# A change to a kernel

A Trainium2 kernel in Tile. Each change is traced through the code before it is run; then its result is given, and at the end why.

## The inputs

From the reference program:

~~~python
D_MODEL = 2048
BATCH = 1
SEQ = 512
DEPTH = 1
CTX_LEN = 256
GRID_W = 64
MIX_WIDTH = D_MODEL
MLSTM_HEAD_DIM = 128
MLSTM_HEADS = (MIX_WIDTH // 2) // MLSTM_HEAD_DIM
MLSTM_WIDTH = MLSTM_HEADS * MLSTM_HEAD_DIM
MLSTM_CHUNK = 128
DIFF_V_DIM = 128
DIFF_QK_DIM = DIFF_V_DIM // 2
DIFF_HEADS = (MIX_WIDTH - MLSTM_WIDTH) // DIFF_V_DIM
DIFF_WIDTH = DIFF_HEADS * DIFF_V_DIM
ROPE_FREQS = DIFF_QK_DIM // 4
ROPE_BASE = 10000.0
Q_BLOCK = 128
D_FF = 5632
CONV_W = 3
N_MOD = 6
EPS = 1e-6
OFF_MQ = 0
OFF_MK = MLSTM_WIDTH
OFF_MV = 2 * MLSTM_WIDTH
OFF_MO = 3 * MLSTM_WIDTH
OFF_MG = 4 * MLSTM_WIDTH
OFF_DQ = OFF_MG + 4 * MLSTM_HEADS
OFF_DK = OFF_DQ + DIFF_HEADS * 2 * DIFF_QK_DIM
OFF_DV = OFF_DK + DIFF_HEADS * 2 * DIFF_QK_DIM
IN_COLS = OFF_DV + DIFF_WIDTH
kernel_name = "hybrid_mlstm_diffattn_convffn_dit_block"
~~~

The reference program's inputs, by name, type and shape:

~~~text
x: float32 [1, 512, 2048]
c: float32 [1, 2048]
ctx: float32 [1, 256, 2048]
c_ctx: float32 [2048]
w_mod: float32 [1, 2048, 12288]
b_mod: float32 [1, 12288]
g_pre_mix: float32 [1, 2048]
g_post_mix: float32 [1, 2048]
w_in: float32 [1, 2048, 7200]
b_gate: float32 [1, 4, 8]
conv_qk_w: float32 [1, 3, 2048]
conv_qk_b: float32 [1, 2048]
g_mlstm: float32 [1, 1024]
lambda_q1: float32 [1, 64]
lambda_k1: float32 [1, 64]
lambda_q2: float32 [1, 64]
lambda_k2: float32 [1, 64]
g_diff: float32 [1, 128]
w_out: float32 [1, 2048, 2048]
g_pre_ffn: float32 [1, 2048]
g_post_ffn: float32 [1, 2048]
w_up: float32 [1, 2048, 11264]
conv_ffn_w: float32 [1, 3, 11264]
conv_ffn_b: float32 [1, 11264]
w_down: float32 [1, 5632, 2048]
~~~

## The kernel

This version passes the check below. Parts that the changes do not touch are left out, as marked.

~~~python
from contextlib import ExitStack
import concourse.bass as bass
import concourse.tile as tile
from concourse import mybir
F32 = mybir.dt.float32
F32R = mybir.dt.float32r
AF = mybir.ActivationFunctionType
ALU = mybir.AluOpType
AX = mybir.AxisListType
PSUM = bass.MemoryType.PSUM
DRAM = bass.MemoryType.DRAM
P = 128
D = 2048
KT = 16
TL = 512
TC = 256
TA = TL + TC
NH = 8
# ... lines 19 to 22 left out
QS = 64 ** -0.5
KS = 128 ** -0.5
MQ, MK, MV, MO, DQ, DK, DV = 0, 8, 16, 24, 32, 40, 48
MG = 56
# ... lines 27 to 29 left out
MIXG = [[0, 1, 2, 3], [8, 9, 10, 11], [4, 5, 12, 13], [6, 7, 14, 15]]
# ... lines 31 to 36 left out
    return out, off
COLS, NCOLS = _cols([
    ("c2", 32), ("bA", 32), ("gpm", 16),
    ("bg", 1), ("cqk", 64), ("gml", 8), ("gdf", 1), ("cff", 88 * 4), ("lam", 256),
])
# ... lines 42 to 50 stand in the diff
        his, los = [], []
        if act:
            bh, bl = self.act("wact"), self.act("wact")
        for j in range(n // 512):
            if j % 2 == 0:
                w = min(1024, n - j * 512)
                raw = self.p_raw.tile([P, 1024], F32, tag="raw", name="raw")
                self.nc.sync.dma_start(raw[:, :w], src[:, j * 512:j * 512 + w])
            if act:
                hi, lo = bh[:, j, :], bl[:, j, :]
            else:
                hi = self.p_w.tile([P, 512], F32R, tag="whi", name="whi")
                lo = self.p_w.tile([P, 512], F32R, tag="wlo", name="wlo")
# ... lines 64 to 68 left out
            return his[p][:, q:q + w], los[p][:, q:q + w]
        return get
    def act(self, name):
        return self.p_act.tile([P, 4, 512], F32R, tag="act", name=name)
    def split(self, hi, lo, src):
# ... lines 74 to 80 stand in the diff
    def setup(self, ctx):
        nc, tc, I = self.nc, self.tc, self.I
        e = ctx.enter_context
        self.p_c = e(tc.tile_pool(name="const", bufs=1))
        self.p_slot = e(tc.tile_pool(name="slots", bufs=30))
        self.p_act = e(tc.tile_pool(name="acts", bufs=8))
        self.p_raw = e(tc.tile_pool(name="raw", bufs=3))
        self.p_w = e(tc.tile_pool(name="w", bufs=4))
        self.p_s = e(tc.tile_pool(name="small", bufs=2))
        self.ps_mm = e(tc.tile_pool(name="ps_mm", bufs=2, space=PSUM))
        self.ps_cx = e(tc.tile_pool(name="ps_cx", bufs=1, space=PSUM))
        self.ps_big = e(tc.tile_pool(name="ps_big", bufs=1, space=PSUM))
        self.ps_sm = e(tc.tile_pool(name="ps_sm", bufs=3, space=PSUM))
        self.dram = e(tc.tile_pool(name="scr", bufs=1, space=DRAM))
# ... lines 95 to 98 left out
        self.ident = self.T("ident")
        self.ones = self.T("ones")
        self.mhalf = self.p_c.tile([P, 8], F32, name="mhalf")
        nc.vector.memset(self.mhalf, -0.5)
    def C(self, n):
        a, b = COLS[n]
        return self.cols[:, a:b]
    def T(self, n):
        a, b = TABS[n]
        return self.tabs[:, a:b]
# ... lines 109 to 112 left out
    def rms_bcast(self, xs, w, name):
        nc = self.nc
        def tmp(n):
            return self.p_st.tile([P, 512], F32, tag=n, name=name + n, bufs=2 if n in ("rsq", "rrb") else 1)
        acc = tmp("racc")
        for k in range(KT):
            if k == 0:
                nc.scalar.activation(acc[:, :w], xs[0], AF.Square)
            else:
                sq = tmp("rsq")
                nc.scalar.activation(sq[:, :w], xs[k], AF.Square)
                nc.vector.tensor_tensor(acc[:, :w], acc[:, :w], sq[:, :w], ALU.add)
# ... lines 125 to 157 stand in the diff
                                self.C("gpm")[:, kt:kt + 1], ALU.add, ALU.mult)
    def modulate_in(self, kt, which, x, rb, w, hi, lo):
        nc = self.nc
        s = self.modc[:, kt, 2 + which:3 + which]
        sh = self.modc[:, kt, which:which + 1]
        nc.vector.tensor_tensor(x, x, rb[:, :w], ALU.mult)
        nc.scalar.activation(hi, x, AF.Identity, bias=sh, scale=s)
        nc.vector.tensor_scalar(x, x, s, sh, ALU.mult, ALU.add)
        nc.vector.tensor_tensor(lo, x, hi.bitcast(F32), ALU.subtract)
    def modb_steps(self):
        nc, I = self.nc, self.I
        for q in range(4):
            for cc in range(4):
                acc = self.slot("macc")
                for kg in range(4):
                    for j in range(4):
                        if j % 2 == 0:
                            raw = self.p_raw.tile([P, 1024], F32, tag="raw", name="raw")
                            nc.sync.dma_start(raw, I["wmB"][q, cc, kg, :, j * 512:(j + 2) * 512])
                        kc = kg * 4 + j
                        c = self.c1[:, kc:kc + 1]
                        r = raw[:, j % 2 * 512:(j % 2 + 1) * 512]
                        if kc == 0:
                            nc.vector.tensor_scalar(acc, r, c, None, ALU.mult)
                        else:
# ... lines 183 to 200 stand in the diff
        self.modc = pc.tile([P, KT, 4], F32, name="modc_sb")
        self.bA1 = pc.tile([P, KT], F32, name="bA1")
        self.c1 = pc.tile([P, KT], F32, name="c1")
# ... lines 204 to 210 stand in the diff
        nc.scalar.activation(l2, l2, AF.Exp)
        nc.vector.tensor_tensor(self.nlam, l2[:, 1:2], l2[:, 0:1], ALU.subtract)
        nc.vector.tensor_scalar(self.nlam, self.nlam, -LAM_INIT, None, ALU.add)
        self.steps = self.modb_steps()
        self.nstep = 0
        self.mix = [None] * KT
        self.mix_d = self.dram.tile([KT, P, TL], F32, name="mix_d")
# ... lines 218 to 253 stand in the diff
            next(self.steps, None)
    def lat_tile(self, m):
        ps, _ = self.proj(m, False)
        self.acc[m] = self.slot("acc")
        self.nc.scalar.copy(self.acc[m], ps)
    def spill(self, ms):
        for m in ms:
            self.nc.gpsimd.dma_start(self.acc_d[m], self.acc.pop(m))
    def startup(self):
        nc, I = self.nc, self.I
        self.csil = self.p_st.tile([P, KT, 32], F32, name="csil", bufs=1)
        c2 = self.C("c2").rearrange("p (k j) -> p k j", j=2)
        th = self.p_st.tile([P, KT, 2], F32, name="cth", bufs=1)
        nc.scalar.activation(th, c2, AF.Tanh, scale=0.5)
# ... lines 268 to 277 left out
        rb = self.rms_bcast(xs, TL, "rx")
        self.ah = [self.act("lhi") for _ in range(4)]
        self.al = [self.act("llo") for _ in range(4)]
        def prep(kt):
            self.mod_a(kt)
            hi, lo = self.hl(kt)
            self.modulate_in(kt, 0, xs[kt], rb, TL, hi, lo)
        for kt in range(KB):
# ... lines 286 to 291 stand in the diff
                    for kt in range((kb + 1) * KB + half * KB // 2, (kb + 1) * KB + (half + 1) * KB // 2):
                        prep(kt)
                for j in range(6):
                    m = FIRST[half * 6 + j]
                    n += 1
                    if n % 5 < 2:
                        ps = self.ps_mm.tile([P, 512], F32, tag="mm", name="mm0")
                    else:
                        ps = self.ps_sm.tile([P, 512], F32, tag="sm", name="mm0")
                    for k2 in range(KB):
                        self.mm3(ps, *get((j * KB + k2) * P, P), *self.hl(kb * KB + k2), k2 == 0, k2 == KB - 1)
                    if kb == 0:
                        self.acc[m] = self.slot("acc")
# ... lines 305 to 322 stand in the diff
    def proj(self, m, with_ctx):
        get = self.load_w(self.I["w1"][m], 2048)
        psl = self.ps_mm.tile([P, 512], F32, tag="mm", name="mm")
        psc = None
        if with_ctx:
            psc = self.ps_cx.tile([P, 512], F32, tag="cx", name="cx")[:, :TC]
# ... lines 329 to 338 stand in the diff
        nc = self.nc
        pa = self.p_at1
        self.cos = self.slot("cos")
        self.sin = self.slot("sin")
# ... lines 343 to 345 left out
        c = self.C("cqk").rearrange("p (a b) -> p a b", b=4)
        nc.vector.tensor_scalar(self.cw[:, 0:8, :], c[:, 0:8, :], 0.5, None, ALU.mult)
        nc.vector.tensor_scalar(self.cw[:, 8:16, :], c[:, 8:16, :], 0.5 * KS, None, ALU.mult)
        self.gml = pa.tile([P, 8], F32, name="gml")
# ... lines 350 to 367 stand in the diff
                nc.vector.tensor_copy(dst[0:8, 0:TC], gc[r:r + 8, :])
                nc.vector.tensor_copy(dst[0:8, TC:TA], gl[r:r + 8, :])
                nc.vector.tensor_copy(dst[32:40, 0:TL], gl[r + 32:r + 40, :])
                nc.vector.tensor_copy(dst[32:40, TL:TA], gc[r + 32:r + 40, :])
# ... lines 372 to 402 left out
            W_ = F_
# ... lines 404 to 406 left out
            nc.vector.tensor_tensor(v3(S_), v3(I_), bc(ml), ALU.subtract)
            nc.vector.tensor_scalar(S_[0:8, 0:P], S_[0:8, 0:P], dl[0:8, 1:2], None, ALU.add)
            nc.vector.tensor_scalar(S_[32:40, TA - P:TA], S_[32:40, TA - P:TA], dl[32:40, 4:5], None, ALU.add)
            nc.scalar.activation(S_, S_, AF.Exp)
# ... lines 411 to 416 stand in the diff
            self.flcol = pa.tile([P, 6, 2, 8], F32, name="flcol")
# ... lines 418 to 461 stand in the diff
        w = self.cw[:, 8 + h, :]
        self.conv3(k[:, 0:TC], psc, w, TC)
# ... lines 464 to 542 stand in the diff
            po = self.ps_sm.tile([P, 512], F32, tag="sm", name="o")
            js = slice(j * P, (j + 1) * P)
# ... lines 545 to 557 stand in the diff
            nc.vector.reciprocal(den, den)
# ... lines 559 to 572 stand in the diff
        nc.vector.stream_shuffle(t, src, [i ^ 16 for i in range(32)])
# ... lines 574 to 634 stand in the diff
        else:
            self.mix[k] = t
    def junk(self):
        return self.p_s.tile([P, P], F32, tag="junk", name="junk", bufs=1)
    def get_mix(self, k):
        if self.mix[k] is None:
            self.mix[k] = self.slot("mixr")
            self.nc.sync.dma_start(self.mix[k], self.mix_d[k])
        return self.mix[k]
    def nat_unit(self, get, acts, tt, y, cc, first, pool, tag):
        nc = self.nc
        ts = slice(tt * P, (tt + 1) * P)
# ... lines 647 to 652 stand in the diff
        else:
            nc.vector.tensor_tensor(y[tt][cc], ps, y[tt][cc], ALU.add)
    def nat_group(self, wsrc, acts, y, first, pool, tag):
        for cc in range(4):
            get = self.load_w(wsrc(cc), 2048)
            for tt in range(4):
                self.nat_unit(get, acts, tt, y, cc, first, pool, tag)
    def nat_last(self, wsrc, acts, y, pool, tag, n_act, each, post):
        gets = [self.load_w(wsrc(cc), 2048, act=cc < n_act) for cc in range(4)]
        for tt in range(4):
            for cc in range(4):
                self.nat_unit(gets[cc], acts, tt, y, cc, False, pool, tag)
# ... lines 665 to 671 stand in the diff
    def stat(self, ss, cc, t):
        self.nc.scalar.activation(self.junk5(), t, AF.Square, accum_out=ss[:, cc:cc + 1])
    def junk5(self):
        return self.p_x.tile([P, 512], F32, tag="junk5", name="junk5", bufs=2)
    def stat_done(self, ss):
        r = self.p_s.tile([P, 1], F32, tag="rs1", name="rs1")
        self.nc.vector.reduce_sum(r, ss, axis=AX.X)
        self.rstd(r, r, 1, 1.0 / D)
        return r
    def load_row(self, g):
        out = []
        for cc in range(4):
            t = self.p_x.tile([P, 512], F32, tag="row", name="row", bufs=12)
            self.nc.sync.dma_start(t, self.gg_d[g:g + 1, cc * 512:(cc + 1) * 512].broadcast_to([P, 512]))
            out.append(t)
# ... lines 687 to 695 stand in the diff
        def each(tt, cc):
            self.stat(ssy[tt], cc, y[tt][cc])
            nc.vector.tensor_tensor(y[tt][cc], y[tt][cc], rows[0][cc], ALU.mult)
        def post(tt):
# ... lines 700 to 702 left out
            for cc in range(4):
                xn = self.slot("xn")
                cs = slice(cc * 512, (cc + 1) * 512)
                nc.sync.dma_start(xn, I["xn"][tt, :, cs])
                nc.vector.scalar_tensor_tensor(xn, y[tt][cc], r, xn, ALU.mult, ALU.add)
                self.stat(ss, cc, xn)
                nc.gpsimd.dma_start(self.x1_d[tt, :, cs], xn)
                xs.append(xn)
            r2 = self.stat_done(ss)
# ... lines 712 to 728 stand in the diff
            ts = slice(tt * P, (tt + 1) * P)
# ... lines 730 to 736 stand in the diff
        get = self.load_w(self.I["wu"][m], 2048)
        ps = self.ps_mm.tile([P, 512], F32, tag="mm", name="mm")
        for kt in range(KT):
            self.mm3(ps, *get(kt * P, P), *self.hl(kt), kt == 0, kt == KT - 1)
# ... lines 741 to 747 stand in the diff
        self.y = y = [[None] * 4 for _ in range(4)]
        rows = []
        ssy = [self.new_ss() for _ in range(4)]
        def each(tt, cc):
            self.stat(ssy[tt], cc, y[tt][cc])
            nc.vector.tensor_tensor(y[tt][cc], y[tt][cc], rows[cc], ALU.mult)
        def post(tt):
            r = self.stat_done(ssy[tt])
            for cc in range(4):
                x1 = self.slot("x1")
                cs = slice(cc * 512, (cc + 1) * 512)
# ... lines 759 to 787 left out
def kernel(**inputs):
# ... lines 789 to 792 left out
    A = {k: np.asarray(v) for k, v in inputs.items()}
# ... lines 794 to 815 left out
    wo = A["w_out"][0].reshape(KT, P, 4, 512)[np.array(MIXG)]
# ... lines 817 to 830 left out
    bg = np.zeros((P,), f32)
# ... lines 832 to 838 left out
    cf = np.concatenate([A["conv_ffn_w"][0], A["conv_ffn_b"][0][None]], axis=0)
# ... lines 840 to 859 left out
    rope = np.stack([np.tile(np.cos(ang).T, (2, 1)), np.tile((np.sin(ang) * sgn).T, (2, 1))])
    arrays["rope"] = con(rope.astype(f32))
    nc = bacc.Bacc("TRN2", target_bir_lowering=False, num_devices=1)
    I = {}
# ... lines 864 to 871 left out
~~~

## The check

Each version is built for the chip and then run in the instruction-level simulator with its race detector on. The run must end, and the outputs must be finite and agree with the reference within bounds. A version can fail by a data race, a semaphore race, a deadlock, NaN or inf, wrong values, a read of memory that it has not written, or a refusal by the build. The simulator fills memory that was never written with NaN and refuses most reads of bytes that still belong to an earlier tile. Tile gives a tile its slot at its first write; tiles of one tag take their slots in the order in which the code first writes them, while other ready work may be reordered; a deadlock over slots is found when the kernel is built.

## Change 1, to the kernel above

~~~diff
--- before.py
+++ after.py
@@ -42,9 +42,37 @@
 TABS, NTABS = _cols([
     ("ident", 128), ("mf", 128), ("mb", 128), ("ones", 128), ("sel", 2),
 ])
+class Head:
+    pass
 class Prog:
     def __init__(self, tc, I, out):
         self.tc, self.nc, self.I, self.out = tc, tc.nc, I, out
+        self.pin = False
+        self.ntick = 0
+        self.later = []
+        self.queues = ([], [])
+    def mm(self, *a, **k):
+        return self.pe(self.nc.tensor.matmul(*a, **k))
+    def tr(self, out, in_, ident):
+        return self.pe(self.nc.tensor.transpose(out, in_, ident))
+    def pe(self, ins):
+        if self.pin:
+            self.tc.keep_in_program_order(ins)
+        return ins
+    def tick(self):
+        if not self.pin:
+            return
+        self.ntick += 1
+        while self.later and self.later[0][0] <= self.ntick:
+            self.later.pop(0)[1]()
+        q = self.queues[self.ntick % 2]
+        if q and next(q[0], True):
+            q.pop(0)
+    def defer(self, n, fn):
+        if self.pin:
+            self.later.append((self.ntick + n, fn))
+        else:
+            fn()
     def slot(self, name, dt=F32):
         return self.p_slot.tile([P, 512], dt, tag="slot", name=name)
     def load_w(self, src, n, act=False):
@@ -74,7 +102,7 @@
         self.nc.scalar.copy(hi, src)
         self.nc.vector.tensor_tensor(lo, src, hi.bitcast(F32), ALU.subtract)
     def mm3(self, ps, whi, wlo, ahi, alo, start, stop):
-        mm = self.nc.tensor.matmul
+        mm = self.mm
         mm(ps, whi, ahi, start=start, stop=False)
         mm(ps, whi, alo, start=False, stop=False)
         mm(ps, wlo, ahi, start=False, stop=stop)
@@ -125,33 +153,33 @@
         n = w // P
         pss = self.ps_sm.tile([P, 512], F32, tag="sm", name=name + "_ss")
         for j in range(n):
-            nc.tensor.matmul(pss[:, j:j + 1], acc[:, j * P:(j + 1) * P], self.ones[:, 0:1], start=True, stop=True)
+            self.mm(pss[:, j:j + 1], acc[:, j * P:(j + 1) * P], self.ones[:, 0:1], start=True, stop=True)
         r = self.p_s.tile([P, 4], F32, tag="r4", name=name + "_r")
         self.rstd(r[:, :n], pss[:, :n], n, 1.0 / D)
         dg = tmp("rdg")
         for j in range(n):
             nc.vector.tensor_scalar(dg[:, j * P:(j + 1) * P], self.ident, r[:, j:j + 1], None, ALU.mult)
         psb = self.ps_sm.tile([P, 512], F32, tag="sm", name=name + "_b")
-        nc.tensor.matmul(psb[:, :w], self.ones, dg[:, :w], start=True, stop=True)
+        self.mm(psb[:, :w], self.ones, dg[:, :w], start=True, stop=True)
         rb = tmp("rrb")
         nc.scalar.copy(rb[:, :w], psb[:, :w])
         return rb
     def mod_a(self, kt):
         nc, I = self.nc, self.I
         ps = self.ps_big.tile([P, 1024], F32, tag="big", name="mod")
-        for half in range(2):
-            raw = self.p_mr.tile([P, 2048], F32, tag="mraw", name="mraw")
-            nc.sync.dma_start(raw, I["wmA"][kt, :, half * 2048:(half + 1) * 2048])
-            for j in range(8):
-                kc = half * 8 + j
+        for half in range(4):
+            raw = self.p_mr.tile([P, 1024], F32, tag="mraw", name="mraw")
+            nc.sync.dma_start(raw, I["wmA"][kt, :, half * 1024:(half + 1) * 1024])
+            for j in range(4):
+                kc = half * 4 + j
                 q = kc % 4
-                nc.tensor.matmul(ps[32 * q:32 * q + 32, :256], self.csil[:, kc, :], raw[:, j * 256:(j + 1) * 256],
+                self.mm(ps[32 * q:32 * q + 32, :256], self.csil[:, kc, :], raw[:, j * 256:(j + 1) * 256],
                                  start=kc < 4, stop=kc >= 12, skip_group_check=True, tile_position=(0, 32 * q))
         res = self.p_st.tile([P, 256], F32, tag="mres", name="mres")
         nc.scalar.copy(res[:, :256], ps[:, :256])
         pc = self.ps_cx.tile([P, 512], F32, tag="cx", name="modc")
-        nc.tensor.matmul(pc[:, 0:2], res[:, 0:128], self.T("sel"), start=True, stop=True)
-        nc.tensor.matmul(pc[:, 2:4], res[:, 128:256], self.T("sel"), start=True, stop=True)
+        self.mm(pc[:, 0:2], res[:, 0:128], self.T("sel"), start=True, stop=True)
+        self.mm(pc[:, 2:4], res[:, 128:256], self.T("sel"), start=True, stop=True)
         a = self.C("bA")
         nc.vector.tensor_scalar(self.modc[:, kt, 0:2], pc[:, 0:2], a[:, 2 * kt:2 * kt + 1], None, ALU.add)
         nc.vector.tensor_scalar(self.modc[:, kt, 2:4], pc[:, 2:4], self.bA1[:, kt:kt + 1],
@@ -183,18 +211,21 @@
                             nc.vector.scalar_tensor_tensor(acc, r, c, acc, ALU.mult, ALU.add)
                     if kg < 3:
                         yield
-                pc = self.ps_sm.tile([P, 512], F32, tag="sm", name="modr")
-                cs = slice(cc * 512, (cc + 1) * 512)
-                rb = self.slot("rb")
-                nc.gpsimd.dma_start(rb[0:1, :], I["rows"][q:q + 1, cs])
-                nc.tensor.matmul(pc[0:1, :], self.ones[:, 0:1], acc, start=True, stop=True)
-                nc.vector.tensor_tensor(rb[0:1, :], pc[0:1, :], rb[0:1, :], ALU.add)
-                if q != 1:
-                    rg = self.slot("rg")
-                    nc.gpsimd.dma_start(rg[0:1, :], I["rows"][4 + q:5 + q, cs])
-                    nc.vector.scalar_tensor_tensor(rb[0:1, :], rb[0:1, :], 1.0 if q == 2 else 0.0, rg[0:1, :], ALU.add, ALU.mult)
-                nc.gpsimd.dma_start(self.gg_d[q:q + 1, cs], rb[0:1, :])
+                self.defer(12, lambda q=q, cc=cc, acc=acc: self.modb_row(q, cc, acc))
                 yield
+    def modb_row(self, q, cc, acc):
+        nc, I = self.nc, self.I
+        pc = self.ps_sm.tile([P, 512], F32, tag="sm", name="modr")
+        cs = slice(cc * 512, (cc + 1) * 512)
+        rb = self.slot("rb")
+        nc.gpsimd.dma_start(rb[0:1, :], I["rows"][q:q + 1, cs])
+        self.mm(pc[0:1, :], self.ones[:, 0:1], acc, start=True, stop=True)
+        nc.vector.tensor_tensor(rb[0:1, :], pc[0:1, :], rb[0:1, :], ALU.add)
+        if q != 1:
+            rg = self.slot("rg")
+            nc.gpsimd.dma_start(rg[0:1, :], I["rows"][4 + q:5 + q, cs])
+            nc.vector.scalar_tensor_tensor(rb[0:1, :], rb[0:1, :], 1.0 if q == 2 else 0.0, rg[0:1, :], ALU.add, ALU.mult)
+        nc.gpsimd.dma_start(self.gg_d[q:q + 1, cs], rb[0:1, :])
     def phase_in(self):
         nc, I = self.nc, self.I
         pc = self.p_c
@@ -204,7 +235,7 @@
         self.nlam = pc.tile([P, 1], F32, name="nlam")
         self.gg_d = self.dram.tile([4, D], F32, name="gg_d")
         lam = self.C("lam").rearrange("p (a b) -> p a b", b=64)
-        lt = self.p_s.tile([P, 2, 64], F32, tag="lt", name="lt", bufs=1)
+        lt = self.slot("lt")[:, :128].rearrange("p (a b) -> p a b", b=64)
         l2 = self.p_s.tile([P, 2], F32, tag="l2", name="l2")
         nc.vector.tensor_tensor(lt, lam[:, 0::2, :], lam[:, 1::2, :], ALU.mult)
         nc.vector.reduce_sum(l2, lt, axis=AX.X)
@@ -218,36 +249,44 @@
         self.acc_d = self.dram.tile([48, P, TL], F32, name="acc_d")
         self.acc = {}
         with self.tc.tile_pool(name="start", bufs=2) as self.p_st, \
-                self.tc.tile_pool(name="mraw", bufs=3) as self.p_mr:
+                self.tc.tile_pool(name="mraw", bufs=4) as self.p_mr:
             self.startup()
+            self.spill([b + h for h in (1, 2, 3) for b in (MQ, MO, DQ)])
+            self.context()
             for base in (MQ, MO, DQ):
                 self.lat_tile(base + 4)
-            self.spill([b + h for h in (1, 2, 3, 4) for b in (MQ, MO, DQ)])
-            self.context()
+            self.spill([b + 4 for b in (MQ, MO, DQ)])
         with self.tc.tile_pool(name="at1", bufs=1) as self.p_at1, \
                 self.tc.tile_pool(name="cst", bufs=2) as self.p_cst, \
                 self.tc.tile_pool(name="a3", bufs=14) as self.p_a3:
             self.attn_setup()
-            psl, psc = self.proj(MG, True)
-            self.gates(psl, psc)
+            self.pin = True
+            self.gates_in(*self.proj(MG, True))
+            self.queues[0].append(self.gates())
             for h in range(NH):
-                for base in (MQ, MO, DQ):
-                    if h >= 5:
+                if h >= 5:
+                    for base in (MQ, MO, DQ):
                         self.lat_tile(base + h)
-                    elif h >= 1:
+                elif h >= 1:
+                    for base in (MQ, MO, DQ):
                         t = self.slot("accr")
-                        nc.gpsimd.dma_start(t, self.acc_d[base + h])
+                        nc.sync.dma_start(t, self.acc_d[base + h])
                         self.acc[base + h] = t
-                self.mlstm_qko(h)
-                if h % 2 == 0:
+                hd = Head()
+                if 0 < h < 5:
                     self.step(48)
-                self.mlstm_k(h, *self.proj(MK + h, True))
-                self.mlstm_v(h, *self.proj(MV + h, True))
-                self.mlstm_rest(h)
-                self.diff_q(h)
-                self.diff_k(h, *self.proj(DK + h, True))
-                self.diff_v(h, *self.proj(DV + h, True))
-                self.diff_rest(h)
+                self.diff_q(hd, h)
+                self.diff_k(hd, h, *self.proj(DK + h, True))
+                self.diff_v(hd, h, *self.proj(DV + h, True))
+                self.queues[1].append(self.diff_rest(hd, h))
+                self.mlstm_qo(hd, h)
+                self.mlstm_k(hd, h, *self.proj(MK + h, True))
+                self.mlstm_v(hd, h, *self.proj(MV + h, True))
+                self.queues[0].append(self.mlstm_rest(hd, h))
+            self.phase_out_1()
+            while self.queues[0] or self.queues[1] or self.later:
+                self.tick()
+            self.pin = False
     def step(self, limit):
         if self.nstep < limit:
             self.nstep += 1
@@ -286,6 +325,8 @@
             prep(kt)
         n = 0
         for kb in range(NKB):
+            if kb == 4:
+                self.context_stats()
             for half in range(2):
                 get = self.load_w(I["w0"][kb, half], 1536)
                 if kb + 1 < NKB:
@@ -305,18 +346,19 @@
                         nc.scalar.copy(self.acc[m], ps)
                     else:
                         nc.vector.tensor_tensor(self.acc[m], ps, self.acc[m], ALU.add)
+    def context_stats(self):
+        nc, I = self.nc, self.I
+        self.cxs = []
+        for k in range(0, KT, 2):
+            t = self.p_st.tile([P, 512], F32, tag="cT", name="cT", bufs=8)
+            nc.sync.dma_start(t.rearrange("p (k t) -> p k t", k=2), I["cT"][k // 2])
+            self.cxs += [t[:, :TC], t[:, TC:]]
+        self.rbc = self.rms_bcast(self.cxs, TC, "rc")
     def context(self):
-        nc, I = self.nc, self.I
-        cxs = []
-        for k in range(0, KT, 2):
-            t = self.slot("cT")
-            nc.sync.dma_start(t.rearrange("p (k t) -> p k t", k=2), I["cT"][k // 2])
-            cxs += [t[:, :TC], t[:, TC:]]
-        rbc = self.rms_bcast(cxs, TC, "rc")
         self.chl = []
         for kt in range(KT):
             t = self.slot("chl", F32R)
-            self.modulate_in(kt, 1, cxs[kt], rbc, TC, t[:, :TC], t[:, TC:])
+            self.modulate_in(kt, 1, self.cxs[kt], self.rbc, TC, t[:, :TC], t[:, TC:])
             self.chl.append(t)
     def hl(self, kt):
         return self.ah[kt // 4][:, kt % 4, :], self.al[kt // 4][:, kt % 4, :]
@@ -329,10 +371,13 @@
         for g in range(4):
             for kt in range(4 * g, 4 * g + 4):
                 self.mm3(psl, *get(kt * P, P), *self.hl(kt), kt == 0, kt == KT - 1)
+                if kt % 2 == 1:
+                    self.tick()
             if with_ctx:
                 for kt in range(4 * g, 4 * g + 4):
                     c = self.chl[kt]
                     self.mm3(psc, *get(kt * P, P), c[:, :TC], c[:, TC:], kt == 0, kt == KT - 1)
+                self.tick()
         self.step(48)
         return psl, psc
     def attn_setup(self):
@@ -350,18 +395,21 @@
         nc.vector.tensor_scalar(self.gml, self.C("gml"), 0.5, None, ALU.mult)
         self.gdf = pa.tile([P, 1], F32, name="gdf")
         nc.vector.tensor_scalar(self.gdf, self.C("gdf"), 1.0 - LAM_INIT, None, ALU.mult)
-    def gates(self, psl, psc):
+    def gates_in(self, psl, psc):
+        nc = self.nc
+        bg = self.C("bg")
+        self.gl, self.gc = self.slot("g_lat"), self.slot("g_ctx")[:, :TC]
+        nc.scalar.activation(self.gl, psl, AF.Identity, bias=bg)
+        nc.scalar.activation(self.gc, psc, AF.Identity, bias=bg)
+    def gates(self):
         nc = self.nc
         R = 40
-        bg = self.C("bg")
         pg = self.p_s
+        gl, gc = self.gl, self.gc
         if True:
             def g(name):
                 return self.p_a3.tile([R, TA], F32, tag="a3", name=name)
             I_, F_, L_, b_, M_ = g("g_i"), g("g_f"), g("g_l"), g("g_b"), g("g_m")
-            gl, gc = self.slot("g_lat"), self.slot("g_ctx")[:, :TC]
-            nc.scalar.activation(gl, psl, AF.Identity, bias=bg)
-            nc.scalar.activation(gc, psc, AF.Identity, bias=bg)
             nc.vector.memset(I_, 0.0)
             nc.vector.memset(F_, 0.0)
             for dst, r in ((I_, 0), (F_, 64)):
@@ -411,6 +459,18 @@
             nc.scalar.activation(dl, dl, AF.Exp)
             nc.vector.tensor_tensor(b_, b_, M_, ALU.add)
             nc.scalar.activation(b_, b_, AF.Exp, scale=-1.0)
+            self.row_d = self.dram.tile([2, 2, NH, TL], F32, name="row_d")
+            self.dec_d = self.dram.tile([2, NH, 6], F32, name="dec_d")
+            for i, t in enumerate((M_, W_)):
+                nc.gpsimd.dma_start(self.row_d[i, 0], t[0:8, TC:TA])
+                nc.gpsimd.dma_start(self.row_d[i, 1], t[32:40, 0:TL])
+            nc.gpsimd.dma_start(self.dec_d[0], dl[0:8, :])
+            nc.gpsimd.dma_start(self.dec_d[1], dl[32:40, :])
+            self.dec = self.p_at1.tile([P, 2, NH, 6], F32, name="dec")
+            nc.gpsimd.dma_start(self.dec.rearrange("p a b c -> p (a b c)"),
+                                self.dec_d.rearrange("a b c -> (a b c)").unsqueeze(0).broadcast_to([P, 96]))
+            for _ in range(9):
+                yield
             pa = self.p_at1
             self.acol = pa.tile([P, 6, 2, 8], F32, name="acol")
             self.wscol = pa.tile([P, 6, 2, 8], F32, name="wscol")
@@ -418,44 +478,29 @@
             for src, dst in ((I_, self.acol), (S_, self.wscol), (b_, self.flcol)):
                 ps = self.ps_sm.tile([P, 512], F32, tag="sm", name="gt")
                 for j in range(6):
-                    nc.tensor.transpose(ps[:, j * R:(j + 1) * R], src[:, j * P:(j + 1) * P], self.ident[:R, :R])
+                    self.tr(ps[:, j * R:(j + 1) * R], src[:, j * P:(j + 1) * P], self.ident[:R, :R])
                 pv = ps[:, :6 * R].rearrange("p (a b) -> p a b", b=R)
                 for d in range(2):
                     nc.scalar.copy(dst[:, :, d, :], pv[:, :, 32 * d:32 * d + 8])
-            self.row_d = self.dram.tile([2, 2, NH, TL], F32, name="row_d")
-            self.dec_d = self.dram.tile([2, NH, 6], F32, name="dec_d")
-            for i, t in enumerate((M_, W_)):
-                nc.gpsimd.dma_start(self.row_d[i, 0], t[0:8, TC:TA])
-                nc.gpsimd.dma_start(self.row_d[i, 1], t[32:40, 0:TL])
-            nc.gpsimd.dma_start(self.dec_d[0], dl[0:8, :])
-            nc.gpsimd.dma_start(self.dec_d[1], dl[32:40, :])
-            self.dec = pa.tile([P, 2, NH, 6], F32, name="dec")
-            nc.gpsimd.dma_start(self.dec.rearrange("p a b c -> p (a b c)"),
-                                self.dec_d.rearrange("a b c -> (a b c)").unsqueeze(0).broadcast_to([P, 96]))
+                yield
     def conv3(self, dst, src, w, n):
         nc = self.nc
         nc.scalar.activation(dst, src, AF.Identity, bias=w[:, 3:4], scale=w[:, 1:2])
         nc.vector.scalar_tensor_tensor(dst[:, 1:n], src[:, 0:n - 1], w[:, 0:1], dst[:, 1:n], ALU.mult, ALU.add)
         nc.vector.scalar_tensor_tensor(dst[:, 0:n - 1], src[:, 1:n], w[:, 2:3], dst[:, 0:n - 1], ALU.mult, ALU.add)
-    def mlstm_qko(self, h):
+    def mlstm_qo(self, hd, h):
         nc = self.nc
         q = self.slot("q")
         self.conv3(q, self.acc.pop(MQ + h), self.cw[:, h, :], TL)
         th = self.slot("qth")
         nc.scalar.activation(th, q, AF.Tanh)
         nc.vector.scalar_tensor_tensor(q, th, 1.0, q, ALU.add, ALU.mult)
-        self.q = q
+        hd.q = q
         to = self.acc.pop(MO + h)
         nc.scalar.activation(to, to, AF.Tanh, scale=0.5)
         nc.vector.tensor_scalar(to, to, 1.0, self.gml[:, h:h + 1], ALU.add, ALU.mult)
-        self.to = to
-        self.mrow, self.wrow = [], []
-        for d in range(2):
-            for i, lst in ((0, self.mrow), (1, self.wrow)):
-                t = self.slot("row")
-                nc.gpsimd.dma_start(t, self.row_d[i, d, h:h + 1, :].broadcast_to([P, TL]))
-                lst.append(t)
-    def mlstm_k(self, h, psl, psc):
+        hd.to = to
+    def mlstm_k(self, hd, h, psl, psc):
         nc = self.nc
         k = self.p_a3.tile([P, 774], F32, tag="a3", name="k")
         th = self.p_a3.tile([P, 774], F32, tag="a3", name="kth")
@@ -464,79 +509,88 @@
         self.conv3(k[:, TC:TA], psl, w, TL)
         nc.scalar.activation(th[:, :TA], k[:, :TA], AF.Tanh, scale=1.0 / KS)
         nc.vector.scalar_tensor_tensor(k[:, :TA], th[:, :TA], 1.0, k[:, :TA], ALU.add, ALU.mult)
-        self.k = k
-        parts = self.tr6(k, "kt")
-        self.kw = []
-        for d in range(2):
-            t = self.p_a3.tile([P, 774], F32, tag="a3", name="kw")
-            self.kw.append(t[:, :TA].rearrange("p (c d) -> p c d", d=P))
-        for a0, n, pv in parts:
-            for d, a, b, s in ((0, 0, 5, 0), (1, 0, 2, 4), (1, 3, 6, 1)):
-                lo, hi = max(a, a0), min(b, a0 + n)
-                if lo < hi:
-                    nc.vector.tensor_tensor(self.kw[d][:, lo:hi, :], pv[:, lo - a0:hi - a0, :],
-                                            self.wscol[:, s + lo - a:s + hi - a, d, h:h + 1].broadcast_to([P, hi - lo, P]),
-                                            ALU.mult)
+        hd.k = k
     def tr6(self, src, name):
         out = []
         for a, n in ((0, 4), (4, 2)):
             ps = self.ps_sm.tile([P, 512], F32, tag="sm", name=name)
             for j in range(n):
-                self.nc.tensor.transpose(ps[:, j * P:(j + 1) * P], src[:, (a + j) * P:(a + j + 1) * P], self.ident)
+                self.tr(ps[:, j * P:(j + 1) * P], src[:, (a + j) * P:(a + j + 1) * P], self.ident)
             out.append((a, n, ps[:, :n * P].rearrange("p (c d) -> p c d", d=P)))
         return out
-    def v_nat(self, psl, psc, w):
-        nc = self.nc
+    def v_in(self, psl, psc):
         vt = self.p_a3.tile([P, 774], F32, tag="a3", name="vt")
-        nc.scalar.copy(vt[:, 0:TC], psc)
-        nc.scalar.copy(vt[:, TC:TA], psl)
+        self.nc.scalar.copy(vt[:, 0:TC], psc)
+        self.nc.scalar.copy(vt[:, TC:TA], psl)
+        return vt
+    def v_nat(self, vt, w):
         v = self.p_a3.tile([P, 6, 129], F32, tag="a3", name="v")
         for a, n, pv in self.tr6(vt, "vtp"):
-            nc.scalar.copy(v[:, a:a + n, 0:P], pv)
+            self.nc.scalar.copy(v[:, a:a + n, 0:P], pv)
         if w > P:
-            nc.vector.memset(v[:, :, P:P + 1], 1.0)
+            self.nc.vector.memset(v[:, :, P:P + 1], 1.0)
         return v
-    def mlstm_v(self, h, psl, psc):
-        self.v = self.v_nat(psl, psc, 129)
-    def mlstm_rest(self, h):
-        nc = self.nc
-        q, k, v = self.q, self.k, self.v
-        C = []
+    def mlstm_v(self, hd, h, psl, psc):
+        hd.v = self.v_in(psl, psc)
+    def mlstm_rest(self, hd, h):
+        nc = self.nc
+        q, k = hd.q, hd.k
+        mrow, wrow = [], []
         for d in range(2):
-            kw = self.kw[d]
-            c = self.p_cst.tile([P, 4, 129], F32, tag="cst", name="cst")
-            order = (2, 3, 4, 5) if d == 0 else (5, 4, 3, 2)
-            ps = self.ps_sm.tile([P, 512], F32, tag="sm", name="st")
-            nc.tensor.matmul(ps[:, :129], kw[:, 0, :], v[:, 0, :], start=True, stop=False)
-            nc.tensor.matmul(ps[:, :129], kw[:, 1, :], v[:, 1, :], start=False, stop=True)
-            nc.scalar.copy(c[:, 0, :], ps[:, :129])
-            for i in range(3):
-                blk = order[i]
-                col = blk if d == 0 else blk - 2
-                ps = self.ps_sm.tile([P, 512], F32, tag="sm", name="st")
-                nc.tensor.matmul(ps[:, :129], kw[:, blk, :], v[:, blk, :], start=True, stop=True)
-                nc.vector.scalar_tensor_tensor(c[:, i + 1, :], c[:, i, :], self.dec[:, d, h, col:col + 1],
-                                               ps[:, :129], ALU.mult, ALU.add)
-            C.append(c)
-        pss = self.ps_sm.tile([P, 512], F32, tag="sm", name="s")
-        for j in range(4):
-            nc.tensor.matmul(pss[:, j * P:(j + 1) * P], k[:, TC + j * P:TC + (j + 1) * P], q[:, j * P:(j + 1) * P],
-                             start=True, stop=True)
-        pw, qw = [], []
+            for i, lst in ((0, mrow), (1, wrow)):
+                t = self.slot("row")
+                nc.sync.dma_start(t, self.row_d[i, d, h:h + 1, :].broadcast_to([P, TL]))
+                lst.append(t)
         for d in range(2):
-            w = self.mrow[d]
+            w = mrow[d]
             m = self.T("mf") if d == 0 else self.T("mb")
             for j in range(4):
                 col = 2 + j if d == 0 else j
-                nc.vector.scalar_tensor_tensor(w[:, j * P:(j + 1) * P], self.mrow[d][:, j * P:(j + 1) * P],
-                                               self.acol[:, col, d, h:h + 1], m,
-                                               ALU.subtract, ALU.max)
+                nc.vector.scalar_tensor_tensor(w[:, j * P:(j + 1) * P], w[:, j * P:(j + 1) * P],
+                                               self.acol[:, col, d, h:h + 1], m, ALU.subtract, ALU.max)
             nc.scalar.activation(w, w, AF.Exp, scale=-1.0)
-            nc.vector.tensor_tensor(w, pss, w, ALU.mult)
-            pw.append(w)
-            t = self.wrow[d]
-            nc.gpsimd.tensor_tensor(t, q, t, ALU.mult)
-            qw.append(t)
+            nc.gpsimd.tensor_tensor(wrow[d], q, wrow[d], ALU.mult)
+        parts = self.tr6(k, "kt")
+        kw = []
+        for d in range(2):
+            t = self.p_a3.tile([P, 774], F32, tag="a3", name="kw")
+            kw.append(t[:, :TA].rearrange("p (c d) -> p c d", d=P))
+        for a0, n, pv in parts:
+            for d, a, b, s in ((0, 0, 5, 0), (1, 0, 2, 4), (1, 3, 6, 1)):
+                lo, hi = max(a, a0), min(b, a0 + n)
+                if lo < hi:
+                    nc.vector.tensor_tensor(kw[d][:, lo:hi, :], pv[:, lo - a0:hi - a0, :],
+                                            self.wscol[:, s + lo - a:s + hi - a, d, h:h + 1].broadcast_to([P, hi - lo, P]),
+                                            ALU.mult)
+        yield
+        v = self.v_nat(hd.v, 129)
+        yield
+        pss = self.ps_sm.tile([P, 512], F32, tag="sm", name="s")
+        for j in range(4):
+            self.mm(pss[:, j * P:(j + 1) * P], k[:, TC + j * P:TC + (j + 1) * P], q[:, j * P:(j + 1) * P],
+                    start=True, stop=True)
+        for d in range(2):
+            nc.vector.tensor_tensor(mrow[d], pss, mrow[d], ALU.mult)
+        yield
+        C = [self.p_cst.tile([P, 4, 129], F32, tag="cst", name="cst") for _ in range(2)]
+        ps = self.ps_sm.tile([P, 512], F32, tag="sm", name="st")
+        for d in range(2):
+            o = ps[:, d * 129:(d + 1) * 129]
+            self.mm(o, kw[d][:, 0, :], v[:, 0, :], start=True, stop=False)
+            self.mm(o, kw[d][:, 1, :], v[:, 1, :], start=False, stop=True)
+        for d in range(2):
+            nc.scalar.copy(C[d][:, 0, :], ps[:, d * 129:(d + 1) * 129])
+        yield
+        for d in range(2):
+            blks = (2, 3, 4) if d == 0 else (5, 4, 3)
+            ps = self.ps_sm.tile([P, 512], F32, tag="sm", name="st")
+            for i, blk in enumerate(blks):
+                self.mm(ps[:, i * 129:(i + 1) * 129], kw[d][:, blk, :], v[:, blk, :], start=True, stop=True)
+            for i, blk in enumerate(blks):
+                col = blk if d == 0 else blk - 2
+                nc.vector.scalar_tensor_tensor(C[d][:, i + 1, :], C[d][:, i, :], self.dec[:, d, h, col:col + 1],
+                                               ps[:, i * 129:(i + 1) * 129], ALU.mult, ALU.add)
+            yield
         hn = self.slot("hn")
         ss = self.p_s.tile([P, 4], F32, tag="hss", name="hss")
         for j in range(4):
@@ -545,13 +599,12 @@
             for d in range(2):
                 o = po[:, d * 129:(d + 1) * 129]
                 st = j if d == 0 else 3 - j
-                nc.tensor.matmul(o, pw[d][:, js], v[:, 2 + j, :], start=True, stop=False)
-                nc.tensor.matmul(o, qw[d][:, js], C[d][:, st, :], start=False, stop=True)
+                self.mm(o, mrow[d][:, js], v[:, 2 + j, :], start=True, stop=False)
+                self.mm(o, wrow[d][:, js], C[d][:, st, :], start=False, stop=True)
             den = self.p_s.tile([P, 2], F32, tag="den", name="den")
             fl = self.p_s.tile([P, 2], F32, tag="fl", name="fl")
             nc.vector.tensor_copy(fl[:, 0:1], self.flcol[:, 2 + j, 0, h:h + 1])
             nc.vector.tensor_copy(fl[:, 1:2], self.flcol[:, j, 1, h:h + 1])
-            pd = po[:, 128:387:129]
             pd = po[:, :258].rearrange("p (a b) -> p a b", b=129)[:, :, 128]
             nc.vector.scalar_tensor_tensor(den, pd, -1.0, fl, ALU.mult, ALU.max)
             nc.vector.tensor_tensor(den, pd, den, ALU.max)
@@ -559,14 +612,18 @@
             nc.scalar.activation(hn[:, js], po[:, 0:P], AF.Copy, scale=den[:, 0:1])
             nc.vector.scalar_tensor_tensor(hn[:, js], po[:, 129:257], den[:, 1:2], hn[:, js], ALU.mult, ALU.add)
             nc.scalar.activation(self.junk(), hn[:, js], AF.Square, accum_out=ss[:, j:j + 1])
+            yield
         self.rstd(ss, ss, 4, 1.0 / P)
         h3 = hn.rearrange("p (a b) -> p a b", b=P)
         nc.vector.tensor_tensor(h3, h3, ss.unsqueeze(2).broadcast_to([P, 4, P]), ALU.mult)
+        yield
+        yield
         pt = self.ps_sm.tile([P, 512], F32, tag="sm", name="ht")
         for j in range(4):
-            nc.tensor.transpose(pt[:, j * P:(j + 1) * P], hn[:, j * P:(j + 1) * P], self.ident)
-        nc.vector.tensor_tensor(self.to, pt, self.to, ALU.mult)
-        self.put_mix(h, self.to)
+            self.tr(pt[:, j * P:(j + 1) * P], hn[:, j * P:(j + 1) * P], self.ident)
+        nc.vector.tensor_tensor(hd.to, pt, hd.to, ALU.mult)
+        self.put_mix(h, hd.to)
+        yield
     def rope(self, dst, src):
         nc = self.nc
         t = self.slot("rot")
@@ -574,61 +631,90 @@
         nc.vector.tensor_tensor(t, t, self.sin, ALU.mult)
         nc.vector.tensor_tensor(dst, src, self.cos, ALU.mult)
         nc.vector.tensor_tensor(dst, dst, t, ALU.add)
-    def diff_q(self, h):
-        a = self.acc.pop(DQ + h)
-        self.rope(a, a)
-        self.dq = a
-    def diff_k(self, h, psl, psc):
+    def diff_q(self, hd, h):
+        hd.dq = self.acc.pop(DQ + h)
+        self.rope(hd.dq, hd.dq)
+    def diff_k(self, hd, h, psl, psc):
         nc = self.nc
         k = self.p_a3.tile([P, 774], F32, tag="a3", name="dk")
         nc.scalar.copy(k[:, 0:TC], psc)
         nc.scalar.copy(k[:, TC:TA], psl)
         self.rope(k[:, TC:TA], k[:, TC:TA])
-        self.dk = k
-    def diff_v(self, h, psl, psc):
-        self.dv = self.v_nat(psl, psc, P)
-    def diff_rest(self, h):
-        nc = self.nc
-        q, k, v = self.dq, self.dk, self.dv
+        hd.dk = k
+    def diff_v(self, hd, h, psl, psc):
+        hd.dv = self.v_in(psl, psc)
+    def diff_rest(self, hd, h):
+        nc = self.nc
+        q, k = hd.dq, hd.dk
         on = self.slot("on")
         ss = self.p_s.tile([P, 4], F32, tag="oss", name="oss")
-        for t in range(4):
+        st = {}
+        def score(t, c):
+            if c == 0:
+                st[t] = ([], self.p_s.tile([P, 2], F32, tag="z", name="z", bufs=3),
+                         self.p_s.tile([P, 2], F32, tag="mx", name="mx", bufs=3))
+            pr, z, mx = st[t]
+            cs = slice(64 * c, 64 * c + 64)
             ts = slice(t * P, (t + 1) * P)
-            pr = []
-            z = self.p_s.tile([P, 2], F32, tag="z", name="z")
-            mx = self.p_s.tile([P, 2], F32, tag="mx", name="mx")
-            for c in range(2):
-                cs = slice(64 * c, 64 * c + 64)
-                ps = self.ps_big.tile([P, 1024], F32, tag="big", name="sc")
-                nc.tensor.matmul(ps[:, 0:512], q[cs, ts], k[cs, 0:512], start=True, stop=True)
-                nc.tensor.matmul(ps[:, 512:TA], q[cs, ts], k[cs, 512:TA], start=True, stop=True)
-                nc.vector.reduce_max(mx[:, c:c + 1], ps[:, :TA], axis=AX.X)
-                nc.vector.tensor_scalar(mx[:, c:c + 1], mx[:, c:c + 1], -QS, None, ALU.mult)
-                p = self.p_a3.tile([P, 774], F32, tag="a3", name="p")
-                nc.scalar.activation(p[:, :TA], ps[:, :TA], AF.Exp, bias=mx[:, c:c + 1], scale=QS, accum_out=z[:, c:c + 1])
-                pr.append(p)
-            rz = self.p_s.tile([P, 2], F32, tag="rz", name="rz")
-            cf = self.p_s.tile([P, 1], F32, tag="cf", name="cf")
-            nc.vector.reciprocal(rz, z)
-            nc.vector.scalar_tensor_tensor(cf, rz[:, 1:2], z[:, 0:1], self.nlam, ALU.mult, ALU.mult)
-            nc.vector.scalar_tensor_tensor(pr[0][:, :TA], pr[1][:, :TA], cf, pr[0][:, :TA], ALU.mult, ALU.add)
+            ps = self.ps_big.tile([P, 1024], F32, tag="big", name="sc")
+            self.mm(ps[:, 0:512], q[cs, ts], k[cs, 0:512], start=True, stop=True)
+            self.mm(ps[:, 512:TA], q[cs, ts], k[cs, 512:TA], start=True, stop=True)
+            nc.vector.reduce_max(mx[:, c:c + 1], ps[:, :TA], axis=AX.X)
+            nc.vector.tensor_scalar(mx[:, c:c + 1], mx[:, c:c + 1], -QS, None, ALU.mult)
+            p = self.p_a3.tile([P, 774], F32, tag="a3", name="p")
+            nc.scalar.activation(p[:, :TA], ps[:, :TA], AF.Exp, bias=mx[:, c:c + 1], scale=QS, accum_out=z[:, c:c + 1])
+            pr.append(p)
+            if c == 1:
+                rz = self.p_s.tile([P, 2], F32, tag="rz", name="rz", bufs=3)
+                cf = self.p_s.tile([P, 1], F32, tag="cf", name="cf")
+                nc.vector.reciprocal(rz, z)
+                nc.vector.scalar_tensor_tensor(cf, rz[:, 1:2], z[:, 0:1], self.nlam, ALU.mult, ALU.mult)
+                nc.vector.scalar_tensor_tensor(pr[0][:, :TA], pr[1][:, :TA], cf, pr[0][:, :TA], ALU.mult, ALU.add)
+                st[t] = (pr[0], rz)
+        def ptr(t):
+            p, rz = st[t]
             pT = self.p_a3.tile([P, 774], F32, tag="a3", name="pT")
-            for a, n, pv in self.tr6(pr[0], "pt"):
+            for a, n, pv in self.tr6(p, "pt"):
                 nc.scalar.copy(pT[:, a * P:(a + n) * P].rearrange("p (c d) -> p c d", d=P), pv)
+            st[t] = (pT, rz)
+        def pv(t):
+            pT, rz = st.pop(t)
+            ts = slice(t * P, (t + 1) * P)
             po = self.ps_sm.tile([P, 512], F32, tag="sm", name="do")
             for j in range(6):
-                nc.tensor.matmul(po[:, :P], pT[:, j * P:(j + 1) * P], v[:, j, 0:P], start=j == 0, stop=j == 5)
+                self.mm(po[:, :P], pT[:, j * P:(j + 1) * P], v[:, j, 0:P], start=j == 0, stop=j == 5)
             nc.scalar.activation(on[:, ts], po[:, :P], AF.Copy, scale=rz[:, 0:1])
             nc.scalar.activation(self.junk(), on[:, ts], AF.Square, accum_out=ss[:, t:t + 1])
+        score(0, 0)
+        yield
+        v = self.v_nat(hd.dv, P)
+        yield
+        score(0, 1)
+        yield
+        for t in range(1, 4):
+            score(t, 0)
+            yield
+            ptr(t - 1)
+            yield
+            score(t, 1)
+            yield
+            pv(t - 1)
+            yield
+        ptr(3)
+        yield
+        pv(3)
         self.rstd(ss, ss, 4, 1.0 / P)
         o3 = on.rearrange("p (a b) -> p a b", b=P)
         nc.vector.tensor_tensor(o3, o3, ss.unsqueeze(2).broadcast_to([P, 4, P]), ALU.mult)
+        yield
+        yield
         pt = self.ps_sm.tile([P, 512], F32, tag="sm", name="ot")
         for j in range(4):
-            nc.tensor.transpose(pt[:, j * P:(j + 1) * P], on[:, j * P:(j + 1) * P], self.ident)
+            self.tr(pt[:, j * P:(j + 1) * P], on[:, j * P:(j + 1) * P], self.ident)
         m = self.slot("mixd")
         nc.scalar.activation(m, pt, AF.Copy, scale=self.gdf)
         self.put_mix(8 + h, m)
+        yield
     def put_mix(self, k, t):
         if k % 8 < 6:
             self.nc.gpsimd.dma_start(self.mix_d[k], t)
@@ -647,6 +733,8 @@
         ps = pool.tile([P, 512], F32, tag=tag, name="nat")
         for j in range(4):
             self.mm3b(ps, acts[0][j][:, ts], acts[1][j][:, ts], *get(j * 512, 512), j == 0, j == 3)
+            if j % 2 == 1:
+                self.tick()
         if first:
             y[tt][cc] = self.slot("y")
             nc.scalar.copy(y[tt][cc], ps)
@@ -665,7 +753,7 @@
                 each(tt, cc)
             post(tt)
     def mm3b(self, ps, ahi, alo, whi, wlo, start, stop):
-        mm = self.nc.tensor.matmul
+        mm = self.mm
         mm(ps, ahi, whi, start=start, stop=False)
         mm(ps, ahi, wlo, start=False, stop=False)
         mm(ps, alo, whi, start=False, stop=stop)
@@ -687,9 +775,22 @@
         return out
     def new_ss(self):
         return self.p_s.tile([P, 4], F32, tag="ss4", name="ss4", bufs=4)
+    def mix_acts(self, g):
+        hi, lo = self.act("mhi"), self.act("mlo")
+        for j, k in enumerate(MIXG[g]):
+            self.split(hi[:, j, :], lo[:, j, :], self.get_mix(k))
+        return [hi[:, j, :] for j in range(4)], [lo[:, j, :] for j in range(4)]
+    def phase_out_1(self):
+        self.y = [[None] * 4 for _ in range(4)]
+        nxt = self.mix_acts(0)
+        for g in range(3):
+            cur = nxt
+            if g < 2:
+                nxt = self.mix_acts(g + 1)
+            self.nat_group(lambda cc: self.I["wo"][cc, g], cur, self.y, g == 0, self.ps_mm, "mm")
     def phase_out(self):
         nc, I = self.nc, self.I
-        self.y = y = [[None] * 4 for _ in range(4)]
+        y = self.y
         self.x1_d = self.dram.tile([4, P, D], F32, name="x1_d")
         rows = {}
         ssy = [self.new_ss() for _ in range(4)]
@@ -712,17 +813,10 @@
             for cc in range(4):
                 nc.vector.scalar_tensor_tensor(y[tt][cc], xs[cc], r2, rows[2][cc], ALU.mult, ALU.mult)
                 nc.vector.tensor_tensor(y[tt][cc], y[tt][cc], rows[1][cc], ALU.add)
-        for g in range(4):
-            hi, lo = self.act("mhi"), self.act("mlo")
-            for j, k in enumerate(MIXG[g]):
-                self.split(hi[:, j, :], lo[:, j, :], self.get_mix(k))
-            acts = ([hi[:, j, :] for j in range(4)], [lo[:, j, :] for j in range(4)])
-            if g < 3:
-                self.nat_group(lambda cc: I["wo"][cc, g], acts, y, g == 0, self.ps_mm, "mm")
-            else:
-                for q in (0, 1, 2):
-                    rows[q] = self.load_row(q)
-                self.nat_last(lambda cc: I["wo"][cc, g], acts, y, self.ps_mm, "mm", 3, each, post)
+        acts = self.mix_acts(3)
+        for q in (0, 1, 2):
+            rows[q] = self.load_row(q)
+        self.nat_last(lambda cc: I["wo"][cc, 3], acts, y, self.ps_mm, "mm", 3, each, post)
         self.ah = [self.act("hhi") for _ in range(4)]
         self.al = [self.act("hlo") for _ in range(4)]
         for tt in range(4):
@@ -730,7 +824,7 @@
             for cc in range(4):
                 pt = self.ps_sm.tile([P, 512], F32, tag="sm", name="xt")
                 for j in range(4):
-                    nc.tensor.transpose(pt[:, j * P:(j + 1) * P], y[tt][cc][:, j * P:(j + 1) * P], self.ident)
+                    self.tr(pt[:, j * P:(j + 1) * P], y[tt][cc][:, j * P:(j + 1) * P], self.ident)
                 pt = pt.rearrange("p (a b) -> p a b", b=P)
                 self.split(self.ah[cc][:, :, ts], self.al[cc][:, :, ts], pt)
     def up(self, m):
@@ -741,7 +835,8 @@
         u = self.p_x.tile([P, 512], F32, tag="u", name="u", bufs=4)
         c = self.C("cff").rearrange("p (a b) -> p a b", b=4)
         self.conv3(u, ps, c[:, m, :], TL)
-        self.step(64)
+        if m >= 12:
+            self.step(64)
         return u
     def phase_ffn(self):
         nc, I = self.nc, self.I
~~~

### Trace

1. The hunks in order.
- Head: class `Head`; `pin`, `ntick`, `later`, `queues`; helpers `mm`, `tr`, `pe`, `tick`, `defer`.
- `mm3`, `rms_bcast`, `mod_a`: TensorE calls are wrapped; `mraw` shrinks from 2048 to 1024 columns and its pool goes from 3 to 4 buffers.
- `modb_steps`: the row tail becomes `modb_row`, deferred by 12 ticks (tags `sm`, `slot`).
- `phase_in`: `lt` moves to `slot`; context runs before head 4's latent tiles; queues drive the heads; `accr` loads on sync.
- `startup`, `context`: `cT` goes to `p_st` with 8 buffers, and its statistics run at `kb == 4`.
- `proj`: 8 ticks, or 12 with context.
- `gates`: split, with DRAM writes moved ahead of the transposes.
- mLSTM and diff: generators; state sums share a bank; `z`, `mx`, `rz` get 3 buffers.
- Output: groups 0 to 2 move into `phase_out_1`; FFN steps wait for `m >= 12`.

2. `mod_a`. For `half`=0..3 and `j`=0..3, `kc = half*4+j` covers 0..15, and `q = j`. The operand `raw[:, j*256:(j+1)*256]` ends at 1024, the new width. `start=kc < 4` occurs once per column quadrant. The Trainium skill page on PSUM makes the clear bank by 32-partition quadrant, so the four open groups stay independent. This closes.

3. Space in the start phase, in bytes per partition. `p_st`: racc 2048, rsq 4096, rdg 2048, rrb 4096, csil 2048, cth 128, mres 2048, cT 16384, giving 32896. mraw 4*4096 = 16384. Sum: 49280. The attention phase holds a3 14*3096 = 43344, cst 2*2064 = 4128, and about 1856 of columns with `dec`: about 49330 before padding, near 49470 with it. The shared pools are slots 61440, acts 65536, raw 12288, w 16384: 155648. Constants are about 5600. The limit is about 212,800, which leaves about 51,600 for one phase plus `small`. `small` loses the 512 of `lt` and gains three small buffers; its visible tags total under 2 KiB. Both phases appear to fit, with little margin. Left-out lines 268 to 277 could hold another `p_st` tile; nothing printed shows one.

4. Start-phase lifetimes. `w0` has 1536 columns for six tiles, so `KB` is 2 and there are eight blocks. At `kb == 4` the latent `rrb` is still needed by `prep`, and `rbc` takes the second buffer: `bufs=2` suffices. The eight `cT` tiles stay until `context`, inside the same `with`. Slots: 16 `xs` plus 12 `acc` is 28. Afterwards nine are spilled, then 16 `chl`, 3 head-0 `acc` and 3 of head 4 make 22, plus a `macc`. No excess.

5. Tick arithmetic. MG ends at tick 12. Head 0 adds 48, so it ends at 60. Odd ticks serve `queues[1]`, even ticks `queues[0]`. `next(q[0], True)` returns None at a yield and True only on exhaustion, so the pop is right. Gates need 13 calls; from tick 14 they end at 38. `mlstm_rest(0)` enters at 60, so `row_d`, `acol`, `wscol`, `flcol` and `dec` all exist and are written. Does the early DMA catch M_ or W_ before the final values? Both writes follow their printed uses, and nothing afterwards modifies them. Closed.

6. Queue length. `diff_rest` takes 20 calls and `mlstm_rest` 14. Each head supplies at least 24 calls per queue, so no backlog builds. `diff_rest(h)` runs 12 calls under MK/MV and 8 under the next head.

7. Slot pressure at head 1. Can a first write want a slot held by something that waits on it? Step count before MG is 3 (three `lat_tile` calls). MG completes macc A at 4. MV(0) completes B at 8, deferred to tick 72. The extra `self.step(48)` allocates C. At tick 62 `mlstm_rest(0)` wants four `row` tiles. Live: 16 `chl`, `cos`, `sin` (18); dq(0), on(0) (20); q(0), to(0) (22); three `accr` (25); B and C (27); rows make 31 against 30.

8. Follow it. The fourth row waits for a release. dq(0) has its last read in `score(3, 1)`, diff call 14, at tick 63. Between the two, the pinned TensorE stream has `tr6(k, "kt")` and projection matmuls. `kt` reads `k` and `ident`, and its consumers write `kw` from `wscol`; none needs a row. `score(3, 1)` needs `big`, released by the exp of score(3,0), and a3. No `slot` tile is first written in between. Rows are first consumed on TensorE through `pss` and `mrow` after tick 66. VectorE, ScalarE and DMA work is not pinned. So dq(0) frees and the row gets its slot: a stall, not a cycle.

9. Later points. At tick 72 the live set is 18, on, to, three accr, B, C, four rows: 29. `rb` makes 30; the sum matmul then frees B, and `rg` takes it. Head 2's rows at tick 110: 18+2+2+3+4 and one macc (D) = 30. Head 3 has E alone, head 4 has F alone: 30 each. From head 5 there are no reloads: 22, one or two maccs, four rows is at most 28.

10. a3, 14 buffers. Diff holds at most dk, v and three of p/pT: 5. mLSTM holds k, vt, v and two kw: 5. Ten in DK(1). In MK/MV windows, mLSTM(0) has finished with v, and diff's 5 plus k, kth or vt stays below 9. Gates' own tiles, from left-out lines too, coexist with dk and vt only before they finish at tick 38. Closed as far as printed.

11. PSUM order under pinning. Each generator call takes `sm` tiles and emits their readers before its yield; `tr6` uses two of three. `cx` and `mm` readers are emitted right after `proj`. Shared `st` bank: d=0's two matmuls finish before d=1's `start=True` clears bits; the clear leaves data, per the Trainium skill page on PSUM. The three later sums are single matmuls at columns 0..387, under 512. `po` finishes d=0 before d=1 likewise. Closed.

12. Values. Blocks (2,3,4) and (5,4,3) equal the first three of the former orders, and `col` is unchanged. `mrow` is masked, exponentiated, then multiplied by `pss`, as before. `rz` has two live at once in three buffers. In `ptr` the loop name `pv` is local, so the function `pv` is intact.

13. Output. `phase_out_1` reads mix 0..5 and 8..13, all put before head 7 ends; 6, 7, 14 and 15 are read after the drain loop. y reaches about 10 tiles when the last four rows go, near 20 slots in all. Acts: ah/al are dead after MV(7); three successive pairs rotate. Gate rows q=0..2 need 48 steps: 28 by head 4, then 7 per head reaches 48; deferred rows drain before `load_row`. The remaining 16 steps fit in `m >= 12`. The DRAM rows are Tile tiles, so readers on sync are ordered with gpsimd writers.

14. Weighing. No certain fault was found. The riskiest access is the fourth `row` tile of head 0, 31 wanted of 30; `score(3, 1)` one tick later frees dq(0) with no dependence on it. Residual risks are the tight space total and the builder's handling of pinned order. The forecast is a pass.

Verdict before the run: it passes the check (chance of passing: 77 in 100).

### Result

The version passed the check.

## Why change 1 passed

A near version produced NaN or inf:

~~~text
NonfiniteError: gg_d_97 has 65536 nan elements, 100%
~~~

From that version to this one:

~~~diff
--- before.py
+++ after.py
@@ -274,4 +274,6 @@
                         self.acc[base + h] = t
                 hd = Head()
+                if 0 < h < 5:
+                    self.step(48)
                 self.diff_q(hd, h)
                 self.diff_k(hd, h, *self.proj(DK + h, True))
~~~

The near version broke on the count of `self.step(48)` calls before `load_row(2)`. The rule comes from the code: `modb_steps` yields four times per `(q, cc)`, so rows 0 to 2 need 3*4*4 = 48 steps.

The passing version makes 3 calls in the head-4 `lat_tile` calls, 1 in the `MG` projection, 4 per head in heads 0 to 4 (20), 7 per head in heads 5 to 7 (21), and 4 from `if 0 < h < 5: self.step(48)`. That is 49, capped at 48. The 48th falls in `proj(MK + 7, True)`. Its `modb_row` is deferred by 12 ticks and is emitted at the 12th and last tick of `proj(MV + 7, True)`, before `phase_out`; the drain loop, which also tests `self.later`, is not needed for it.

Without the added lines the count is 45. Eleven segments (44 steps) are finished and `gg_d[2:3, 1536:2048]` is never written before `load_row(2)` broadcasts it to `[P, 512]`. The message fits exactly: 128*512 = 65536 elements, 100% NaN. The message names only `gg_d_97`; that the read is this segment is likely, from the count. The kernel before the change got its four extra steps from `if h % 2 == 0`, which this diff removes.

On a chip. No chip run of this version is shown, and a pass in the simulator leaves that open.

The trace in hindsight. The forecast was right. Step 13 decided it: 48 steps needed, 28 by head 4, 7 per head after that, and deferred rows drained before `load_row`. It did not say that the margin is a single call (49 against 48).

Step 9 is false in "Head 2's rows at tick 110": `mlstm_rest(hd, 1)` runs there, so the rows are head 1's. Its bound of 28 from head 5 on is also false as a peak, since it leaves out the `acc` tiles of `lat_tile`: 20 ticks into head 6, 16 `chl`, `cos`, `sin`, `to`, `hn`, four rows, two `acc`, two `macc` and `rb` make 29, still within 30. Step 11 is false in "columns 0..387": three sums of 129 fill columns 0 to 386.

The pass settles for the build the doubts over 31 slots wanted of 30 in steps 7 and 8 and the space in step 3. Steps 3 and 10 leaned on left-out lines for `p_st` and the gate tiles.

To carry over. When a change moves or removes calls that advance a background generator, count the calls left before the first read of what it writes, against the yields needed, and check that deferred tails are emitted by then.
